# A change to a kernel

A Trainium2 kernel in raw Bass. Each change is traced through the code before it is run; then its result is given, and at the end why.

## The inputs

From the reference program:

~~~python
D_MODEL = 1024
BATCH = 1
SEQ = 1024
DEPTH = 1
DEC_BATCH = 8
DEC_SEQ = 1
PAST_LEN = 8192
PAGE_SIZE = 128
EPS = 1e-6
POOL_GROUPS = 4
POOL_IN = D_MODEL // 2
POOL_GC = POOL_IN // POOL_GROUPS
POOL_OUT_GC = D_MODEL // POOL_GROUPS
POOL_WINDOWS = (2, 4, 8, 16)
POOL_HIST = max(POOL_WINDOWS) - 1
RET_HEADS = 4
RET_DK = D_MODEL // 8
RET_DV = D_MODEL // RET_HEADS
RET_CHUNK = 128
ROPE_BASE = 10000.0
N_GROUPS = 4
EXPERTS_PER_GROUP = 8
N_EXPERTS = N_GROUPS * EXPERTS_PER_GROUP
TOP_K_EXPERT = 2
D_EXPERT = D_MODEL // 4
MOE_BLOCK = 128
QK_W = RET_HEADS * RET_DK
V_W = RET_HEADS * RET_DV
IN_SPLITS = (POOL_IN, POOL_IN + QK_W, POOL_IN + 2 * QK_W, POOL_IN + 2 * QK_W + V_W, POOL_IN + 2 * QK_W + V_W + D_MODEL)
IN_WIDTH = POOL_IN + 2 * QK_W + V_W + 2 * D_MODEL
kernel_name = 'hybrid_pool_retention_hmoe_step'
_drawn_inputs = setup_inputs
def setup_inputs(seed: int = 0) -> dict:
    key = jax.random.key(seed)
    ks = jax.random.split(key, 18)
    def nrm(k, shape, scale):
        return jax.random.normal(k, shape, jnp.float32) * scale
    return {
        'x_prompt': nrm(ks[0], (BATCH, SEQ, D_MODEL), 1.0),
        'x_sample': nrm(ks[1], (DEC_BATCH, DEC_SEQ, D_MODEL), 1.0),
        'state_pool': nrm(ks[2], (DEPTH, DEC_BATCH, POOL_HIST, POOL_IN), 1.0),
        'state_ret': nrm(ks[3], (DEPTH, DEC_BATCH, RET_HEADS, RET_DK, RET_DV), 0.5),
        'g_mix': 1.0 + nrm(ks[4], (DEPTH, D_MODEL), 0.05),
        'w_in': nrm(ks[5], (DEPTH, D_MODEL, IN_WIDTH), D_MODEL ** -0.5),
        'w_pool': nrm(ks[6], (DEPTH, POOL_GROUPS, POOL_GC, POOL_OUT_GC), POOL_GC ** -0.5),
        'pool_scale': 1.0 + nrm(ks[7], (DEPTH, D_MODEL), 0.1),
        'ret_gn': 1.0 + nrm(ks[8], (DEPTH, D_MODEL), 0.05),
        'w_out': nrm(ks[9], (DEPTH, D_MODEL, D_MODEL), D_MODEL ** -0.5),
        'g_ffn': 1.0 + nrm(ks[10], (DEPTH, D_MODEL), 0.05),
        'w_grp': nrm(ks[11], (DEPTH, D_MODEL, N_GROUPS), D_MODEL ** -0.5),
        'w_exp': nrm(ks[12], (DEPTH, D_MODEL, N_GROUPS, EXPERTS_PER_GROUP), D_MODEL ** -0.5),
        'w1': nrm(ks[13], (DEPTH, N_EXPERTS, D_MODEL, D_EXPERT), D_MODEL ** -0.5),
        'w3': nrm(ks[14], (DEPTH, N_EXPERTS, D_MODEL, D_EXPERT), D_MODEL ** -0.5),
        'w2': nrm(ks[15], (DEPTH, N_EXPERTS, D_EXPERT, D_MODEL), D_EXPERT ** -0.5),
        'g_final': 1.0 + nrm(ks[16], (D_MODEL,), 0.05),
    }
def setup_inputs(seed=0):
    import zlib
    import numpy as np
    out = dict(_drawn_inputs(seed))
    spreads = {}
    factors = {}
    for name, (base, spread) in spreads.items():
        noise = np.random.default_rng([zlib.crc32(name.encode()), seed]).standard_normal(out[name].shape)
        drawn = base * np.exp(spread * noise) if base else spread * noise
        out[name] = __import__('jax').numpy.asarray(drawn.astype(out[name].dtype))
    for name, factor in factors.items():
        out[name] = (out[name] * factor).astype(out[name].dtype)
    return out
~~~

## The kernel

This version passes the check below. Parts that the changes do not touch are left out, as marked.

~~~python
from contextlib import ExitStack
import numpy as np
import concourse.bass as bass
from concourse import mybir
F32 = mybir.dt.float32
F32R = mybir.dt.float32r
BF16 = mybir.dt.bfloat16
I32 = mybir.dt.int32
U32 = mybir.dt.uint32
ALU = mybir.AluOpType
ACT = mybir.ActivationFunctionType
AX = mybir.AxisListType.X
P = 128
D = 1024
KT = D // P
SEQ, NB, NTOK = 1024, 8, 1032
NT = 9
CH = SEQ // P
# ... lines 19 to 24 left out
LAST = NTOK - P
Q3 = 96
NE, EPG, FE = 32, 8, 256
SPILL = 16
HELD = 3
SR, SC = 8 * NB, D // 8
NBLK = NE + SPILL
SLOTS = 4
# ... lines 33 to 37 left out
def shape_constants():
    half = P // 2
    freqs = (10000.0 ** (-np.arange(half, dtype=np.float64) / half)).astype(np.float32)
    pos = np.concatenate([np.arange(SEQ), np.full(NB, PAST)]).astype(np.float32)
    ang = (pos[:, None] * freqs[None, :]).astype(np.float32).astype(np.float64)
    cs = np.zeros((P, 2, NTOK), np.float32)
# ... lines 44 to 64 left out
    m[:, IDENT:IDENT + P] = np.eye(P)
# ... lines 66 to 74 left out
    m[:, LIVE:LIVE + 2 * NT] = np.repeat(tok < NTOK, 2, axis=1)
    m[:, QMASK:QMASK + NB * 32] = (np.arange(32)[None, :] == 24 + np.arange(NB)[:, None]).reshape(1, -1)
    m[:, KMASK:KMASK + NB] = i[:, None] % 32 == 24 + np.arange(NB)[None, :]
    return cs, hc, m
IDENT, BEFORE, ONES, PLACE = 0, P, 2 * P, 3 * P
# ... lines 80 to 85 left out
KMASK = QMASK + NB * 32
IOTA = KMASK + NB
MISC = IOTA + SPILL + 4
class Region:
    def __init__(self, nc, start, size):
        self.nc, self.at, self.end, self.where = nc, start, start + size, {}
    def place(self, name, shape, dtype):
        t = self.nc.alloc_sbuf_tensor_at(name, list(shape), dtype, offset=self.at)
        self.where[name] = self.at
        self.at += -(-int(np.prod(shape[1:])) * 4 // 32) * 32
        assert self.at <= self.end, (name, self.at - self.end)
# ... lines 97 to 100 left out
    def do(self, ins):
        ins.then_inc(self.sem, 1)
        self.n += 1
        self.eng.wait_ge(self.sem, self.base + self.n)
        if self.carrier is not None:
            self.eng.sem_inc(self.carrier, 1)
# ... lines 107 to 118 left out
    steps.do(eng.scalar_tensor_tensor(out=t, in0=mean, scalar=EPS, in1=y, op0=ALU.add, op1=ALU.mult))
    steps.do(eng.scalar_tensor_tensor(out=t, in0=t, scalar=-0.5, in1=y, op0=ALU.mult, op1=ALU.mult))
# ... lines 121 to 124 left out
def step_kernel(nc, x_prompt, x_sample, state_pool, state_ret, g_mix, w_in, w_pool, pool_scale, ret_gn,
# ... lines 126 to 131 left out
    mixed_d = nc.dram_tensor("mixed_d", [NTOK, D], F32).ap()
    h2_d = nc.dram_tensor("h2_d", [NTOK, D], F32).ap()
    sum_d = nc.dram_tensor("sum_d", [NTOK, D], F32).ap()
    with ExitStack() as ctx:
        def sem(name):
            return ctx.enter_context(nc.semaphore(name))
        banks = [ctx.enter_context(nc.psum_tensor(f"bank{i}", [P, 512], F32)) for i in range(8)]
# ... lines 139 to 142 left out
        misc = whole.place("misc", [P, MISC], F32)
# ... lines 144 to 146 left out
        hT = [whole.place(n, [P, KT, NTOK], F32R) for n in ("hT_hi", "hT_lo")]
# ... lines 148 to 151 left out
        wvg_raw = nc.alloc_sbuf_tensor_at("wvg_raw", [P, 3, KT, DV], F32, offset=at_vg)
# ... lines 153 to 160 left out
        rb = Region(nc, at_small, whole.end - at_small)
        cs = rb.place("cs", [P, 2, NTOK], F32)
# ... lines 163 to 165 left out
        qT = rb.place("qT", [P, NTOK], F32)
        kT = rb.place("kT", [P, NTOK], F32)
# ... lines 168 to 171 left out
        wp_raw = nc.alloc_sbuf_tensor_at("wp_raw", [P, DV], F32, offset=rb.where["qx0"])
# ... lines 173 to 183 left out
        qm = rb.place("qm", [P, NB, 32], F32)
        ps32 = rb.place("ps32", [P, 32], F32)
        hist = nc.alloc_sbuf_tensor_at("hist", [P, P], F32, offset=rb.where["scm1"])
        kblk = nc.alloc_sbuf_tensor_at("kblk", [P, NB, P], F32R, offset=rb.where["line2"])
        kw = nc.alloc_sbuf_tensor_at("kw", [P, P], F32, offset=rb.where["line2"])
        ks = nc.alloc_sbuf_tensor_at("ks", [P, P], F32R, offset=rb.where["kz0"])
        vs = nc.alloc_sbuf_tensor_at("vs", [P, DV], F32R, offset=rb.where["v0"])
        rot = nc.alloc_sbuf_tensor_at("rot", [P, TC], F32, offset=rb.where["line2"])
        rh = Region(nc, at_hT, 2 * KT * NTOK * 4)
# ... lines 193 to 195 left out
        mi = [nc.alloc_sbuf_tensor_at("mixed_in0", [P, D], F32, offset=at_raw),
# ... lines 197 to 199 left out
        rc = Region(nc, at_small, whole.end - at_small)
        xr = [rc.place(f"x_again{i}", [P, D], F32) for i in range(2)]
        wo_raw = [nc.alloc_sbuf_tensor_at(f"wo_raw{k}", [P, D], F32, offset=at) for k, at in zip(range(3, KT), [
# ... lines 203 to 208 left out
        slot_hot = nc.alloc_sbuf_tensor_at("slot_hot", [P, NT, 2, P], BF16, offset=rc.at)
# ... lines 210 to 214 left out
        planes = nc.alloc_sbuf_tensor_at("planes", [P, NT, 2, 2, NE], BF16, offset=rc.at)
# ... lines 216 to 220 left out
        idx_tok = rc.place("idx_tok", [P, NBLK], I32)
# ... lines 222 to 227 left out
        w_bf = nc.alloc_sbuf_tensor_at("w_bf", [P, 2 * NT], BF16, offset=rc.at)
# ... lines 229 to 231 left out
        both_b = nc.alloc_sbuf_tensor_at("both_b", [P, NT, NE], BF16, offset=rc.at)
        rc.at += NT * NE * 2
        before_b = nc.alloc_sbuf_tensor_at("before_b", [P, NT + 1, NE], BF16, offset=rc.at)
        rc.at += (NT + 1) * NE * 2
        count_b = nc.alloc_sbuf_tensor_at("count_b", [P, 2, P], BF16, offset=rc.at)
        rc.at += 2 * P * 2
        assert rc.at <= whole.end
# ... lines 239 to 241 left out
        for i in range(SLOTS):
# ... lines 243 to 245 left out
            w13_lo.append(nc.alloc_sbuf_tensor_at(f"w13_lo{i}", [P, 2, KT, FE], F32R, offset=r.where[f"w13_{i}"]))
            w2_lo.append(nc.alloc_sbuf_tensor_at(f"w2_lo{i}", [P, 2, D], F32R, offset=r.where[f"w2_{i}"]))
# ... lines 248 to 253 left out
        ov_hot = nc.alloc_sbuf_tensor_at("ov_hot", [P, 2 * NT, P], BF16, offset=rs_.at)
        rs_.at += 2 * NT * P * 2
        ov_planes = nc.alloc_sbuf_tensor_at("ov_planes", [P, 2 * NT, 6 * SPILL], BF16, offset=rs_.at)
        rs_.at += 2 * NT * 6 * SPILL * 2
        assert rs_.at <= rs_.end
        rr = Region(nc, at_rest, at_hT + 2 * KT * NTOK * 4 - at_rest)
        w13_hi = rr.place("w13_hi", [P, KT, 2, FE], F32R)
        w2_hi = rr.place("w2_hi", [P, 4, 512], F32R)
        rx = Region(nc, at_small, whole.end - at_small)
        xg = [(rx if i < SLOTS - 1 else ry).place(f"xg{i}", [P, D], F32) for i in range(SLOTS)]
# ... lines 264 to 270 left out
        w_planes = nc.alloc_sbuf_tensor_at("w_planes", [P, 2 * NT, 3, NE], BF16, offset=rx.where["y1"])
# ... lines 272 to 275 left out
        held = rc.place("held", [P, 2 * NT], F32)
        held_rows = rc.place("held_rows", [P, NT], F32)
        row_pair = rc.place("row_pair", [P, NT], I32)
        row_held = rc.place("row_held", [P, NT], I32)
        assert rc.at <= whole.end
        fin = nc.alloc_sbuf_tensor_at("fin", [P, NT, D], F32, offset=at_W)
        assert at_W + NT * D * 4 <= rm.where["w2_1"]
        at_s = at_W + CH * D * 4
        fin_s = nc.alloc_sbuf_tensor_at("fin_s", [SR, SC], F32, offset=at_s)
# ... lines 285 to 290 stand in the diff
        LOGIT, TABLE, TOTAL = 0, 128, 320
        GROUP = 3 * P
        FIRST = [(j, tc) for tc in range(3) for j in range(3)]
        def group_cols(g):
            return slice(g * GROUP, min((g + 1) * GROUP, NTOK))
# ... lines 296 to 300 left out
        ident = misc[:, IDENT:IDENT + P]
# ... lines 302 to 304 left out
        def sample_cols(which):
            at = 88 + 32 * which
            return hs[:, at:at + HSTEP * KT].rearrange("p (k n) -> p k n", k=KT)[:, :, 0:NB]
# ... lines 308 to 310 left out
        rows_in = [sem(f"rows_in{t}") for t in range(NT)]
        raw_in = [sem(f"raw_in{i}") for i in range(3)]
        misc_in = sem("misc_in")
        gains_in = sem("gains_in")
# ... lines 315 to 329 left out
        y_out, z_out = sem("y_out"), sem("z_out")
        mix_out = [sem(f"mixed_out{i}") for i in range(2)]
        by_pe = {n: sem(n) for n in (
            "xt_mm", "g_col_mm", "uqk_mm", "g_mm", "v_mm", "kt_mm", "sc_mm", "o_mm", "kv_mm", "skv_mm", "so_mm",
            "ht_mm", "ut_mm", "ct_mm", "w_mm", "w_half_mm", "wo_used", "t2_mm", "l_mm", "count_mm", "list_mm",
# ... lines 335 to 340 left out
        by_dve = {n: sem(n) for n in (
# ... lines 342 to 345 left out
            "y_done", "z_done", "rows_known")}
# ... lines 347 to 350 left out
        S = {**by_pe, **by_act, **by_dve, **by_pool, **by_sp}
# ... lines 352 to 357 left out
        def after(n):
            return max(n, 0) + 1 if isinstance(n, int) else n + 1
        def carried(eng, who):
            eng.sem_inc(carrier[who], 1)
# ... lines 362 to 383 left out
        def first_tile(eng, t):
            eng.dma_start(xall[:, t, :], x_p[t * P:(t + 1) * P, :]).then_inc(rows_in[t], 16)
# ... lines 386 to 449 left out
        SUMS = [16 * len(range(i, NE - HELD, 2)) for i in range(2)]
# ... lines 451 to 457 left out
        def spilled(eng, step, build=None, end=None):
            eng.wait_ge(S["spill_known"], after(1))
            many = eng.value_load(spill[0:1, 2 * SPILL:2 * SPILL + 1], min_val=0, max_val=SPILL)
            with eng.If(many > 0):
                if build is not None:
                    build()
                eng.wait_ge(S["spill_built"], after(1))
                with eng.Fori(0, SPILL) as i:
                    live = eng.value_load(spill[0:1, bass.ds(i, 1)], min_val=0, max_val=1)
                    with eng.If(live > 0):
                        step(NE + i, i)
                    eng.nop()
                if end is not None:
                    end()
                eng.nop()
        def held_in(t):
            n = OVER.index(t)
# ... lines 475 to 483 stand in the diff
            return fin_s[:, :] if ORDER[n] == CH else fin[:, ORDER[n], :]
        def gain_of(n):
            return gfin_s[:, :] if ORDER[n] == CH else gfin_b[:, :]
        def rows_of(n):
            return slice(0, SR if ORDER[n] == CH else P)
        def halves_of(n):
            return (slice(0, 512), slice(512, D)) if n == NT - 1 else (slice(0, SC if ORDER[n] == CH else D),)
        def squares_before(b):
            return SQ3 + b + (b > 1)
        def in_parts(rows):
            return rows.rearrange("r (i c) -> (r i) c", c=SC)
# ... lines 495 to 498 left out
        def load_mixed(sp, t):
# ... lines 500 to 503 left out
            if t == CH:
                sp.dma_start(mi[s][0:NB, :], mixed_d[SEQ:NTOK, :]).then_inc(mi_in[s], 16)
            else:
                sp.dma_start(mi[s][:, :], mixed_d[t * P:(t + 1) * P, :]).then_inc(mi_in[s], 16)
        def load_x(sp, t):
# ... lines 509 to 513 left out
            if t == CH:
                sp.dma_start(xr[s][0:NB, :], x_s).then_inc(xr_in[s], 16)
# ... lines 516 to 534 left out
        def router_loads(sp):
            sp.wait_ge(S["skv_mm"], after(4 * H))
            sp.dma_start(gffn_b[:, :], g_ffn[0:1, :].to_broadcast([P, D])).then_inc(route_in, 16)
# ... lines 538 to 541 left out
        def stage_c_sp(sp):
# ... lines 543 to 546 left out
            def weights(b, s, g):
# ... lines 548 to 555 left out
                else:
                    sp.wait_ge(S["up_used"], after(KT * (b - SLOTS + 1)))
                    if not isinstance(b, int):
                        carried(sp, "sp")
# ... lines 560 to 562 left out
                if not is_first(b, SLOTS + 1):
                    sp.wait_ge(S["down_used"], after(4 * (b - SLOTS)))
                    if not isinstance(b, int):
                        carried(sp, "sp")
                down_weights(sp, expert_of((s - 1) % ROUND, g - (s == 0)), (s - 1) % SLOTS)
            sp.dma_start(gfin_b[:, :], g_final.unsqueeze(0).to_broadcast([P, D])).then_inc(gains_in, 16)
# ... lines 569 to 571 left out
            def more(b, i):
                sp.wait_ge(S["down_used"], after(4 * b))
                carried(sp, "sp")
                e = sp.value_load(spill[0:1, bass.ds(i + SPILL, 1)], min_val=0, max_val=NE - 1)
                up_weights(sp, e, 0)
                down_weights(sp, e, 0)
# ... lines 578 to 599 stand in the diff
                    sp.wait_ge(S["y_done"], after(n + 1 + half.start // 512))
                    sp.dma_start(dst[:, half], tile_of(n)[:, half]).then_inc(y_out, 16)
            sp.wait_ge(y_out, 16 * (NT + 1))
        def turned_mixed(t, b):
            return banks[5 if t == 0 and b == 1 else b][:, :]
# ... lines 605 to 611 left out
        def stage_c_act(act):
            def x2_first_half(t):
                act.wait_ge(S["t2_mm"], after(2 * t + 1))
                act.wait_ge(S["l_mm"], after(t - 1))
# ... lines 616 to 704 left out
            def held_read():
                act.wait_ge(S["z_done"], after(HELD))
                act.sem_inc(S["y_ev"], 4)
            def more(b, i):
# ... lines 709 to 719 left out
                y_out_of_psum(b, 0)
            spilled(act, more, held_read)
            act.activation(small[:, EPSC + 1:EPSC + 2], small[:, EPSC:EPSC + 1], ACT.Sqrt)
            for n in range(NT):
                r, t = rows_of(n), ORDER[n]
# ... lines 725 to 736 stand in the diff
                        act.wait_ge(S["sq_done"], after(squares_before(b)))
                        root_of_means(act, a, b).then_inc(S["root_done"], 1)
        def three(pe, out, lhs, rhs, first, last):
            pe.matmul(out, lhs[0], rhs[0], start=first, stop=False)
            pe.matmul(out, lhs[0], rhs[1], start=False, stop=False)
# ... lines 742 to 756 left out
        def stage_c_pe(pe, last_samples):
# ... lines 758 to 794 left out
            def router(t):
# ... lines 796 to 804 left out
                mm.then_inc(S["l_mm"], 1)
# ... lines 806 to 874 left out
            def idle_products(n, bank):
                for i in range(n):
                    pe.matmul(bank[:, 0:2 * P], ident, misc[:, 0:2 * P], start=True, stop=True)
            idle_products(6, banks[3])
            def spill_list():
# ... lines 880 to 884 left out
            def x_over(b, slot, used):
                pe.wait_ge(xg_in[slot], 16 * used)
                view = xg[slot][:, :].rearrange("p (d k) -> p k d", k=KT)
# ... lines 888 to 946 left out
            def more(b, i):
                x_over(b, 0, MAIN_USES[0] + i + 1)
                up(b, 0, 0)
                a_over(b, 0)
                down(b, 0, 0)
            def spill_start():
                pe.wait_ge(S["y_ev"], after(2 * NE))
# ... lines 954 to 959 stand in the diff
        def low_mixed(dve, t):
            s = t % 2
            for b in range(2):
                dve.wait_ge(S["m_hi"], after(2 * t + b + 1))
                at = (slice(None), slice(4 * b, 4 * b + 4), slice(None))
# ... lines 965 to 967 left out
        def low_samples(dve):
            for b in range(2):
# ... lines 970 to 972 left out
                dve.tensor_tensor(own[:, :, 32:32 + NB], turned_b[:, :, 0:NB], own[:, :, 0:NB], ALU.subtract)\
                    .then_inc(S["m_lo"], 1)
        def stage_c_dve(dve, front, finish_samples, finish_samples_rest):
            steps = front
            do = steps.do
            rev4 = misc[:, REV + 4:REV + 8]
            iota, place = misc[:, IOTA:IOTA + SPILL + 4], misc[:, PLACE:PLACE + P]
            goh, eq4, le = pick_s[:, 0:4], pick_s[:, 4:8], pick_s[:, 8:16]
            top8, hots, at8 = pick_s[:, 16:24], pick_s[:, 24:40], pick_s[:, 40:48].bitcast(U32)
            def along(v, n):
                return v.unsqueeze(2).to_broadcast([P, v.shape[1], n])
            def x2_second_half(t):
                dve.wait_ge(S["t2_mm"], after(2 * t + 2))
                dve.wait_ge(S["l_mm"], after(t - 1))
# ... lines 987 to 1012 left out
            def picks(t):
# ... lines 1014 to 1016 left out
                dve.wait_ge(S["l_mm"], after(t + 1))
                do(first_of(lg[:, 0:4], top, eq4, rev4, rank, goh))
                live = misc[:, LIVE + 2 * t:LIVE + 2 * t + 1]
# ... lines 1020 to 1025 left out
                do(dve.tensor_tensor(hots.rearrange("p (j e) -> p j e", j=2), along(at8[:, 0:2], 8),
                                     iota[:, 0:8].unsqueeze(1).to_broadcast([P, 2, 8]), ALU.is_equal))
                if t == CH:
                    do(dve.tensor_scalar(goh, goh, live, None, ALU.mult))
                do(dve.tensor_tensor(chosen[:, 2 * t:2 * t + 2, :].rearrange("p j (g e) -> p j g e", g=4),
                                     goh.unsqueeze(1).unsqueeze(3).to_broadcast([P, 2, 4, 8]),
                                     hots.rearrange("p (j e) -> p j e", j=2).unsqueeze(2).to_broadcast([P, 2, 4, 8]),
# ... lines 1033 to 1035 left out
                dve.tensor_tensor(planes[:, t, 0, :, :], chosen[:, 2 * t:2 * t + 2, :],
                                  along(misc[:, PAIR:PAIR + 2], NE), ALU.mult)
# ... lines 1038 to 1047 left out
            def places(t):
# ... lines 1049 to 1051 left out
                do(dve.tensor_tensor(tmp_pos[:, :, :], chosen[:, 2 * t:2 * t + 2, :],
                                     banks[7][:, at:at + NE].unsqueeze(1).to_broadcast([P, 2, NE]), ALU.mult))
# ... lines 1054 to 1065 left out
            def add_x_samples(n):
# ... lines 1067 to 1070 left out
                dve.tensor_tensor(x2[0:NB, CH, half], banks[4 + n][32:32 + NB, :], x2[0:NB, CH, half], ALU.add)\
# ... lines 1072 to 1075 left out
            for t in range(1, NT):
# ... lines 1077 to 1081 left out
                if t == 1:
# ... lines 1083 to 1086 left out
                    dve.tensor_copy(count_b[:, :, :].rearrange("p a n -> p (a n)"), misc[:, BEFORE:BEFORE + 2 * P])
# ... lines 1088 to 1108 left out
            do(dve.tensor_scalar(idx_tok[:, 0:NE], idx_pair[:, 0:NE], 1, None, ALU.logical_shift_right))
# ... lines 1110 to 1125 left out
            def weight_planes():
# ... lines 1127 to 1135 left out
                dve.tensor_tensor(w_planes[:, :, :, :], chosen[:, :, :].unsqueeze(2).to_broadcast([P, 2 * NT, 3, NE]),
                                  w_split[:, :, :].unsqueeze(3).to_broadcast([P, 2 * NT, 3, NE]), ALU.mult)\
# ... lines 1138 to 1185 left out
            st = Steps(dve, steps_spill)
            thr = misc[:, THR:THR + 8]
            def spill_known():
                dve.wait_ge(S["count_mm"], after(NT + 1))
                st.do(dve.tensor_reduce(most[:, :], banks[7][:, TOTAL:TOTAL + NE], AX, ALU.max))
# ... lines 1191 to 1198 left out
            def whole_rows():
                for b in range(NE - HELD, NE):
                    rows = xg[b % SLOTS]
                    dve.wait_ge(xg_in[b % SLOTS], 16 * (MAIN_USES[b % SLOTS] + 1))
                    if b == NE - HELD:
                        dve.wait_ge(S["y_ev"], after(2 * b + 2))
                        dve.tensor_tensor(rows[:, :], yb[b % 2][:, :], rows[:, :], ALU.add).then_inc(S["z_done"], 1)
# ... lines 1206 to 1212 left out
                    ins.then_inc(S["z_done"], 1)
            def rows_of_held():
                e = [expert_of(b % ROUND, ROUNDS) for b in range(NE - HELD, NE)]
                st.do(dve.tensor_tensor(held[:, :], chosen[:, :, e[0]], chosen[:, :, e[1]], ALU.add))
                for i in e[2:]:
                    st.do(dve.tensor_tensor(held[:, :], held[:, :], chosen[:, :, i], ALU.add))
                st.do(dve.scalar_tensor_tensor(out=held[:, :], in0=pos[:, :], scalar=float(P), in1=held[:, :],
                                               op0=ALU.is_lt, op1=ALU.mult))
                st.do(dve.tensor_tensor(held_rows[:, :], held[:, 0:2 * NT:2], held[:, 1:2 * NT:2], ALU.add))
# ... lines 1222 to 1229 stand in the diff
            rows_of_held()
            def same_rows():
# ... lines 1232 to 1237 stand in the diff
            def spill_list():
                st.do(dve.tensor_tensor(ov_wide[:, :, :], along(banks[7][:, TOTAL:TOTAL + NE], 8),
                                        thr.unsqueeze(1).to_broadcast([P, NE, 8]), ALU.is_gt))
                ov, ovend, ovstart = (ov_vec[:, i, 0:NE] for i in (1, 2, 3))
                q, rem, blk = (ov_vec[:, i, 0:2 * NT] for i in (4, 5, 6))
                st.do(dve.tensor_reduce(ov, ov_wide[:, :, :], AX, ALU.add))
                st.do(dve.tensor_tensor_scan(ovend, misc[:, ONES:ONES + NE], ov, 0.0, ALU.mult, ALU.add))
                st.do(dve.tensor_tensor(ovstart, ovend, ov, ALU.subtract))
                st.do(dve.tensor_tensor(ov_t8[:, :, :], along(pos[:, :], 8), thr.unsqueeze(1).to_broadcast([P, 2 * NT, 8]),
                                        ALU.is_ge))
                st.do(dve.tensor_reduce(q, ov_t8[:, :, :], AX, ALU.add))
                st.do(dve.scalar_tensor_tensor(out=rem, in0=q, scalar=-128.0, in1=pos[:, :], op0=ALU.mult, op1=ALU.add))
                st.do(dve.tensor_tensor(ov_hot[:, :, :], place.unsqueeze(1).to_broadcast([P, 2 * NT, P]), along(rem, P),
                                        ALU.is_equal))
                st.do(dve.tensor_tensor(ov_tmp[:, :, :], chosen[:, :, :], ovstart.unsqueeze(1).to_broadcast([P, 2 * NT, NE]),
                                        ALU.mult))
                st.do(dve.tensor_reduce(blk, ov_tmp[:, :, :], AX, ALU.add))
                st.do(dve.tensor_tensor(blk, blk, q, ALU.add))
                st.do(dve.tensor_scalar(q, q, 1.0, None, ALU.min))
                st.do(dve.tensor_tensor(blk, blk, q, ALU.mult))
                hot = ov_planes[:, :, 0:SPILL]
                st.do(dve.tensor_tensor(hot, iota[:, 1:SPILL + 1].unsqueeze(1).to_broadcast([P, 2 * NT, SPILL]),
                                        along(blk, SPILL), ALU.is_equal))
                st.do(dve.tensor_tensor(ov_planes[:, :, SPILL:2 * SPILL], hot, along(misc[:, PAIR:PAIR + 2 * NT], SPILL),
                                        ALU.mult))
                for i in range(3):
                    st.do(dve.tensor_tensor(ov_planes[:, :, (3 + i) * SPILL:(4 + i) * SPILL], hot,
                                            along(w_split[:, :, i], SPILL), ALU.mult))
                dve.tensor_tensor(ov_planes[:, :, 2 * SPILL:3 * SPILL], hot, along(misc[:, TILE:TILE + 2 * NT], SPILL),
                                  ALU.mult).then_inc(S["spill_hot"], 1)
                st.do(dve.tensor_tensor(ov_w[:, :, :], ovend.unsqueeze(1).to_broadcast([P, SPILL, NE]),
                                        along(iota[:, 0:SPILL], NE), ALU.is_le))
                st.do(dve.tensor_reduce(ov, ov_w[:, :, :], AX, ALU.add) if NE == SPILL else
                      dve.tensor_reduce(ov[:, 0:SPILL], ov_w[:, :, :], AX, ALU.add))
                st.do(dve.tensor_scalar(spill[:, SPILL:2 * SPILL], ov[:, 0:SPILL], NE - 1.0, None, ALU.min))
                st.do(dve.tensor_scalar(spill[:, 0:SPILL], iota[:, 0:SPILL], ovend[:, NE - 1:NE], None, ALU.is_lt))
                dve.wait_ge(S["spill_mm"], after(1))
                gap, pair = ov_vec[:, 0, 0:SPILL], ov_vec[:, 7, 0:SPILL]
                st.do(dve.tensor_reduce(slot_w[:, NE:NBLK], banks[0][:, 3 * SPILL:6 * SPILL]
                                        .rearrange("p (a e) -> p e a", a=3), AX, ALU.add))
                st.do(dve.tensor_scalar(gap, banks[0][:, 0:SPILL], -4096.0, 4096.0, ALU.mult, ALU.add))
                st.do(dve.tensor_scalar(pair, banks[0][:, 2 * SPILL:3 * SPILL], 2.0 * P, None, ALU.mult))
                st.do(dve.tensor_tensor(pair, pair, banks[0][:, SPILL:2 * SPILL], ALU.add))
                st.do(dve.tensor_tensor(idx_pair[:, NE:NBLK], gap, pair, ALU.add))
                st.do(dve.tensor_scalar(idx_tok[:, NE:NBLK], idx_pair[:, NE:NBLK], 1, None, ALU.logical_shift_right))
                dve.sem_inc(S["spill_built"], 1)
            def more(b, i):
                for q in range(UPS):
                    up_low(b, 0, q)
                x_low(b, 0)
                gate(b, 0)
# ... lines 1289 to 1295 stand in the diff
                    dve.scalar_tensor_tensor(out=tile[:, half], in0=tile[:, half], scalar=small[r, RS + n:RS + n + 1],
                                             in1=gain[:, half], op0=ALU.mult, op1=ALU.mult)\
                        .then_inc(S["y_done"], 1)
            dve.wait_ge(gains_in, GAINS)
            for kind, n in TAIL:
# ... lines 1301 to 1306 left out
        def stage_c_pool(pool):
            last_row = pool.alloc_register("last_row")
            pool.reg_mov(last_row, NTOK - 1)
            for t in range(NT):
                s = t % 2
                pool.wait_ge(S["h2_done"], after(t + 1))
                if t == 2:
                    pool.memset(no_row[:, :], 2 * NTOK).then_inc(S["icol_done"], 1)
                    pool.wait_ge(S["icol_done"], after(1))
                    carried(pool, "pool")
                    pool.indirect_dma_start(
                        out=junk_f[:, :], out_offset=None, in_=x_p,
                        in_offset=bass.IndirectOffsetOnAxis(ap=no_row[:, :], axis=0),
                        bounds_check=SEQ - 1, oob_is_err=False).then_inc(x2_out, 16)
                if t == CH:
                    pool.dma_start(h2_d[SEQ:NTOK, :], h2[s][0:NB, :]).then_inc(h2_out[s], 16)
                    pool.dma_start(sum_d[SEQ:NTOK, :], x2[0:NB, t, :]).then_inc(x2_out, 16)
                else:
                    pool.dma_start(h2_d[t * P:(t + 1) * P, :], h2[s][:, :]).then_inc(h2_out[s], 16)
                    pool.dma_start(sum_d[t * P:(t + 1) * P, :], x2[:, t, :]).then_inc(x2_out, 16)
# ... lines 1327 to 1330 left out
            def gather(b, slot, used, index):
                if not is_first(b, SLOTS):
                    pool.wait_ge(xg_in[slot], 16 * (used - 1))
                    carried(pool, "pool")
                    pool.wait_ge(S["xt2_mm"], after(2 * (b - SLOTS + 1)))
                    carried(pool, "pool")
                elif is_first(b, SLOTS) and slot == SLOTS - 1:
                    pool.wait_ge(x2_out, 16 * (NT + 1))
                if is_first(b, SLOTS):
                    index = idx_tok[:, b:b + 1]
                else:
                    pool.tensor_copy(index, idx_tok[:, bass.ds(b, 1)]).then_inc(S["icol_done"], 1)
                    pool.wait_ge(S["icol_done"], after(b - SLOTS + 2))
                    carried(pool, "pool")
                pool.indirect_dma_start(
                    out=xg[slot][:, :], out_offset=None, in_=h2_d,
                    in_offset=bass.IndirectOffsetOnAxis(ap=index, axis=0),
                    bounds_check=last_row, oob_is_err=False).then_inc(xg_in[slot], 16)
            def scatter(b, s, g, index):
# ... lines 1350 to 1352 left out
                elif not is_first(b, 2) and g is not None:
                    sums_before(pool, s, g)
                    carried(pool, "pool")
                pool.wait_ge(S["y_ev"], after(2 * b + 2))
                carried(pool, "pool")
                if is_first(b, SLOTS):
                    index = idx_tok[:, b:b + 1]
                pool.indirect_dma_start(
                    out=sum_d, out_offset=bass.IndirectOffsetOnAxis(ap=index, axis=0),
                    in_=yb[s2][:, :], in_offset=None,
                    bounds_check=last_row, oob_is_err=False, compute_op=ALU.add).then_inc(sum_out[s2], 16)
# ... lines 1364 to 1368 left out
            for b in range(NE - SLOTS, NE - HELD):
                scatter(b, b - ROUND * ROUNDS, ROUNDS, icol[b % ROUND][:, :])
            def indexed(rows):
                return bass.IndirectOffsetOnAxis(ap=rows, axis=0)
            for i in range(2):
                pool.wait_ge(sum_out[i], SUMS[i])
            for b in range(NE - HELD, NE):
                pool.wait_ge(xg_in[b % SLOTS], 16 * MAIN_USES[b % SLOTS])
                pool.wait_ge(S["xt2_mm"], after(2 * b + 2))
# ... lines 1378 to 1411 stand in the diff
        def _(sp):
            begin(sp, by_sp)
            first_tile(sp, 0)
            first_tile(sp, 2)
            first_load(sp, 0)
# ... lines 1417 to 1426 left out
            sp.dma_start(xall[0:P - NB, CH, :], x_p[LAST:SEQ, :]).then_inc(rows_in[CH], 16)
            sp.dma_start(xall[P - NB:P, CH, :], x_s).then_inc(rows_in[CH], 16)
            sp.dma_start(cs[:, :, :], c_cs).then_inc(turns_in, 16)
            sp.dma_start(hc[:, :, :], c_hc).then_inc(heads_in, 16)
            sp.dma_start(misc[:, P:MISC], c_misc[:, P:MISC]).then_inc(heads_in, 16)
# ... lines 1432 to 1435 left out
            sp.dma_start(gn_b[:, :], ret_gn[0:1, :].to_broadcast([P, D])).then_inc(gains_in, 16)
# ... lines 1437 to 1439 left out
            def store_states(h, g):
                sp.wait_ge(S["s_upd"], after(4 * h + g + 1))
                carried(sp, "sp")
                sp.dma_start(states(ret_s, h, g), sst[g % 2][:, :, :]).then_inc(ss_out[g % 2], 16)
            def load_states(h, g):
                if g >= 2:
                    sp.wait_ge(S["so_mm"], after(4 * h + g - 1))
                    carried(sp, "sp")
                    sp.wait_ge(ss_out[g % 2], 32 * h + 16)
                    carried(sp, "sp")
                sp.dma_start(sst[g % 2][:, :, :], states(state_ret, h, g)).then_inc(ss_in[g % 2], 16)
            def tail(h, between):
                between(0)
                sp.wait_ge(S["state_new"], after(8 * h + 8))
                carried(sp, "sp")
# ... lines 1455 to 1465 left out
                for s, v in ((ss_out[0], 32), (ss_out[1], 32), (st_out, 16), (u_out, 32)):
                    sp.wait_ge(s, v * h + v)
                    carried(sp, "sp")
                sp.sem_inc(S["head_stored"], 1)
            def pool_loads(h, first):
                if not first:
                    sp.wait_ge(S["o_mm"], after(8 * h))
                    carried(sp, "sp")
                    sp.wait_ge(S["wp_ready"], after(h))
                    carried(sp, "sp")
                sp.dma_start(hist[0:NB * HIST, :], state_pool[0].rearrange("b r c -> (b r) c")
# ... lines 1477 to 1479 left out
                sp.dma_start(ps_b[:, :], pool_scale[0:1, bass.ds(h * DV, DV)].to_broadcast([P, DV]))\
                    .then_inc(misc_in, 16)
            def head(h, first, last):
# ... lines 1483 to 1497 left out
                if not first:
                    sp.wait_ge(S["so_mm"], after(4 * h))
                    carried(sp, "sp")
# ... lines 1501 to 1503 left out
                carried(sp, "sp")
# ... lines 1505 to 1533 left out
        def _(act):
# ... lines 1535 to 1538 left out
            def square(t):
                act.wait_ge(rows_in[t], 32 if t == CH else 16)
# ... lines 1541 to 1564 left out
            def between_u(n):
# ... lines 1566 to 1574 left out
                elif n == 2:
# ... lines 1576 to 1580 left out
                    act.activation(sample_cols(0), hT[0][:, :, SEQ:NTOK], ACT.Copy)
                    for q in range(6, 10):
                        round_piece(act, q, 0, q)
            def head(h, first, last):
                act.wait_ge(S["v_mm"], after(9 * h))
                for n in range(3):
# ... lines 1587 to 1601 left out
                    else:
                        act.activation(line[0][:, HIST + 2 * TC:HIST + SEQ], bank[:, 0:TC - NB], ACT.Copy)
                        act.activation(line[0][:, HIST + SEQ + HIST:SPAN:16], bank[:, TC - NB:TC], ACT.Copy)\
# ... lines 1605 to 1608 left out
                tail = line[0][:, HIST + SEQ:SPAN].rearrange("p (b s) -> p b s", s=16)
                act.activation(tail[:, :, 0:HIST], banks[4][:, 0:NB * HIST].rearrange("p (b s) -> p b s", b=NB),
# ... lines 1611 to 1659 left out
        def _(pe):
# ... lines 1661 to 1666 left out
            def h_over(g, ks):
                for t in range(3 * g, 3 * g + 3) if g < 2 else (CH, 6, 7):
                    if ks[0] == 0:
                        pe.wait_ge(S["normed"], after((t if g < 2 else CH) + 1))
                    at = (t % 3) * P if t < CH else 2 * P - (P - NB)
# ... lines 1672 to 1709 left out
            def first_products():
                for i, (j, tc) in enumerate(FIRST):
# ... lines 1712 to 1733 left out
                    if i == 6:
                        pe.wait_ge(misc_in, 48)
                        pe.transpose(banks[4][:, 0:NB * HIST], hist[0:NB * HIST, :],
                                     ident[0:NB * HIST, 0:NB * HIST]).then_inc(S["ht_mm"], 1)
            def head(h, first):
                if first:
                    first_products()
                for n in range(9 if not first else 0):
# ... lines 1742 to 1756 left out
                    if n == 7:
                        pe.wait_ge(misc_in, 48 * h + 48)
                        pe.wait_ge(S["kz_ev"], after(9 * h))
                        pe.transpose(banks[4][:, 0:NB * HIST], hist[0:NB * HIST, :],
                                     ident[0:NB * HIST, 0:NB * HIST]).then_inc(S["ht_mm"], 1)
# ... lines 1762 to 1765 left out
                pe.transpose(banks[5][:, P:2 * P], line[0][:, HIST + SEQ:SPAN], ident).then_inc(S["ut_mm"], 1)
# ... lines 1767 to 1861 left out
        def _(dve):
# ... lines 1863 to 1968 left out
            def head(h, first, last):
# ... lines 1970 to 2025 left out
                def pool_means():
# ... lines 2027 to 2039 left out
                    dve.tensor_copy(ps32[:, 24:32], a[:, HIST + SEQ + HIST:SPAN:16]).then_inc(S["pool_ready"], 1)
# ... lines 2041 to 2106 left out
        def _(pool):
            pool.dma_start(misc[:, 0:P], c_misc[:, 0:P]).then_inc(const_in, 16)
            pool.dma_start(gmix[0:KT, :], g_mix[0].rearrange("(k p) -> k p", p=P)).then_inc(const_in, 16)
            begin(pool, by_pool)
            pool.wait_ge(gains_in, 16)
# ... lines 2112 to 2163 left out
~~~

## The check

Each version is built for the chip and then run in the instruction-level simulator with its race detector on. The run must end, and the outputs must be finite and agree with the reference within bounds. A version can fail by a data race, a semaphore race, a deadlock, NaN or inf, wrong values, a read of memory that it has not written, or a refusal by the build. The simulator fills memory that was never written with NaN and refuses most reads of bytes that still belong to an earlier tile.

## Change 1, to the kernel above

~~~diff
--- before.py
+++ after.py
@@ -285,6 +285,9 @@
         gfin_s = nc.alloc_sbuf_tensor_at("gfin_s", [SR, SC], F32, offset=at_s + 4 * SC)
         same_row = nc.alloc_sbuf_tensor_at("same_row", [SR, NB, 8], F32, offset=at_s + 8 * SC)
         row_of = nc.alloc_sbuf_tensor_at("row_of", [SR, NB], F32, offset=at_s + 12 * SC)
+        held_s = nc.alloc_sbuf_tensor_at("held_s", [SR, SC], F32, offset=at_s + 16 * SC)
+        spread = nc.alloc_sbuf_tensor_at("spread", [NB, NB, 8], F32, offset=at_s + 20 * SC)
+        keep = nc.alloc_sbuf_tensor_at("keep", [SR, 2], F32, offset=at_s + 24 * SC)
         SS, MS, RS = 0, 9, 18
         TX = 36
         STAT, MEAN, VAR, GUESS, HALF, TMP, NOW, GCOL, EPSC, GFCOL = 48, 54, 55, 56, 57, 58, 60, 72, 80, 84
@@ -475,9 +478,8 @@
             slot = SLOTS - HELD + n % HELD
             return xg_in[slot], 16 * (MAIN_USES[slot] + 2 + n // HELD)
         SQ2, SQ3, ROOT2, ROOT3 = NT + 1, 2 * NT + 1, 5, 5 + NT
-        AGAIN = (CH, 0, 1)
-        OVER = tuple(t for t in range(CH) if t not in AGAIN)
-        ORDER = (CH, 0, 2, 1, 3, 4, 5, 6, 7)
+        OVER = tuple(range(CH))
+        ORDER = (CH,) + OVER
         NORM_GROUPS = ((0, 2), (2, 4), (4, 6), (6, 9))
         GAINS = 16 * (2 + NB)
         def tile_of(n):
@@ -578,22 +580,24 @@
             def tiles_landed():
                 for t in OVER:
                     sp.wait_ge(rows_in[t], 32)
+                sp.wait_ge(rows_in[CH], 48)
             def tiles_again():
                 sp.wait_ge(S["parts_ready"], after(1))
                 sp.wait_ge(gains_in, GAINS)
                 for t in OVER:
                     sp.dma_start(fin[:, t, :], sum_d[t * P:(t + 1) * P, :]).then_inc(gains_in, 16)
+                sp.dma_start(fin_s[:, :], in_parts(sum_d[SEQ:NTOK, :])).then_inc(gains_in, 16)
             for i in range(2):
                 sp.wait_ge(sum_out[i], SUMS[i])
             for t in OVER:
                 sp.dma_start(fin[:, t, :], sum_d[t * P:(t + 1) * P, :]).then_inc(rows_in[t], 16)
+            sp.dma_start(fin_s[:, :], in_parts(sum_d[SEQ:NTOK, :])).then_inc(rows_in[CH], 16)
             for r in range(NB):
                 sp.dma_start(gfin_s[8 * r:8 * r + 8, :], g_final.rearrange("(i c) -> i c", c=SC)).then_inc(gains_in, 16)
             spilled(sp, more, tiles_landed, tiles_again)
             sp.wait_ge(z_out, 16 * HELD)
-            sp.dma_start(fin_s[:, :], in_parts(sum_d[SEQ:NTOK, :])).then_inc(rows_in[CH], 16)
-            for t in (0, 1):
-                sp.dma_start(fin[:, t, :], sum_d[t * P:(t + 1) * P, :]).then_inc(rows_in[t], 16)
+            sp.wait_ge(rows_in[CH], 48)
+            sp.dma_start(held_s[:, :], in_parts(mixed_d[SEQ:NTOK, :])).then_inc(rows_in[CH], 16)
             for n, t in enumerate(ORDER):
                 dst = y_prompt[0, t * P:(t + 1) * P, :] if t < CH else in_parts(y_sample.rearrange("b o d -> (b o) d"))
                 for half in halves_of(n):
@@ -725,12 +729,12 @@
                 if t in OVER:
                     act.wait_ge(*held_in(t))
                 else:
-                    act.wait_ge(rows_in[t], 48 if t == CH else 32)
+                    act.wait_ge(S["z_done"], after(HELD + 1))
                 act.wait_ge(S["sq_done"], after(squares_before(n)))
                 act.activation(junk_f[r, 0:tile_of(n).shape[1]], tile_of(n), ACT.Square, scale=D ** -0.5,
                                accum_out=small[r, SS + n:SS + n + 1]).then_inc(S["sq_done"], 1)
                 if n == 1:
-                    act.wait_ge(S["l_mm"], after(NT + 1))
+                    act.wait_ge(S["l_mm"], after(NT + 2))
                     act.activation(small[0:SR, SS:SS + 1], banks[4][0:SR, 0:1], ACT.Copy).then_inc(S["sq_done"], 1)
                 for a, b in NORM_GROUPS:
                     if b == n + 1:
@@ -954,6 +958,8 @@
                 spill_list()
             spilled(pe, more, spill_start)
             pe.wait_ge(S["rows_known"], after(2))
+            pe.matmul(banks[4][0:SR, 1:2], spread[:, :, :].rearrange("p r i -> p (r i)"), held_rows[0:NB, CH:NT],
+                      start=True, stop=True).then_inc(S["l_mm"], 1)
             pe.wait_ge(S["sq_done"], after(SQ3 + 1))
             pe.matmul(banks[4][0:SR, 0:1], same_row[:, :, :].rearrange("p r i -> p (r i)"), small[0:SR, SS:SS + 1],
                       start=True, stop=True).then_inc(S["l_mm"], 1)
@@ -1222,8 +1228,8 @@
                 st.do(dve.scalar_tensor_tensor(
                     out=row_pair[:, :], in0=misc[:, TILE:TILE + 2 * NT:2], scalar=2.0 * P,
                     in1=misc[:, PAIR:PAIR + 1].to_broadcast([P, NT]), op0=ALU.mult, op1=ALU.add))
-                st.do(dve.tensor_scalar(held_rows[:, :], held_rows[:, :], -8192.0, 8192.0, ALU.mult, ALU.add))
-                st.do(dve.tensor_tensor(row_pair[:, :], held_rows[:, :], row_pair[:, :], ALU.add))
+                st.do(dve.tensor_scalar(held[:, 0:NT], held_rows[:, :], -8192.0, 8192.0, ALU.mult, ALU.add))
+                st.do(dve.tensor_tensor(row_pair[:, :], held[:, 0:NT], row_pair[:, :], ALU.add))
                 dve.tensor_scalar(row_held[:, :], row_pair[:, :], 1, None, ALU.logical_shift_right)\
                     .then_inc(S["rows_known"], 1)
             whole_rows()
@@ -1232,6 +1238,7 @@
                 dve.wait_ge(S["down_used"], after(4 * (NE - HELD + 1)))
                 st.do(dve.tensor_reduce(row_of[:, :], misc[0:SR, IDENT:IDENT + SR].rearrange("p (r i) -> p r i", i=8),
                                         AX, ALU.add))
+                dve.tensor_copy(spread[:, :, :], misc[0:NB, IDENT:IDENT + NB].unsqueeze(2).to_broadcast([NB, NB, 8]))
                 dve.tensor_copy(same_row[:, :, :], row_of[:, :].unsqueeze(2).to_broadcast([SR, NB, 8]))\
                     .then_inc(S["rows_known"], 1)
             same_rows()
@@ -1289,7 +1296,17 @@
                 a_low(b, 0)
                 for q in range(DOWNS):
                     down_low(b, 0, q)
-            spilled(dve, more, spill_list)
+            def sample_rows():
+                dve.wait_ge(S["l_mm"], after(NT + 1))
+                dve.tensor_copy(keep[:, 0:1], banks[4][0:SR, 1:2])
+                do(dve.tensor_scalar(keep[:, 1:2], banks[4][0:SR, 1:2], -1.0, 1.0, ALU.mult, ALU.add))
+                dve.wait_ge(rows_in[CH], 48)
+                do(dve.tensor_scalar(fin_s[:, :], fin_s[:, :], keep[:, 1:2], None, ALU.mult))
+                dve.wait_ge(rows_in[CH], 64)
+                dve.scalar_tensor_tensor(out=fin_s[:, :], in0=held_s[:, :], scalar=keep[:, 0:1], in1=fin_s[:, :],
+                                         op0=ALU.mult, op1=ALU.add).then_inc(S["z_done"], 1)
+            spilled(dve, more, spill_list, lambda: dve.wait_ge(gains_in, GAINS + 16 * NT))
+            sample_rows()
             def scale_rows(n):
                 r, tile, gain = rows_of(n), tile_of(n), gain_of(n)
                 for half in halves_of(n):
@@ -1378,34 +1395,49 @@
                 pool.indirect_dma_start(out=xg[b % SLOTS][:, :], out_offset=None, in_=sum_d,
                                         in_offset=indexed(idx_tok[:, b:b + 1]),
                                         bounds_check=last_row, oob_is_err=False).then_inc(xg_in[b % SLOTS], 16)
-            for t in OVER:
-                pool.wait_ge(rows_in[t], 32)
+            def rows_back(b, d):
+                pool.indirect_dma_start(out=d, out_offset=indexed(idx_tok[:, b:b + 1]),
+                                        in_=xg[b % SLOTS][:, :], in_offset=None,
+                                        bounds_check=last_row, oob_is_err=False).then_inc(z_out, 16)
             for i, b in enumerate(range(NE - HELD, NE)):
                 pool.wait_ge(S["z_done"], after(i + 1))
-                pool.indirect_dma_start(out=sum_d, out_offset=indexed(idx_tok[:, b:b + 1]),
-                                        in_=xg[b % SLOTS][:, :], in_offset=None,
-                                        bounds_check=last_row, oob_is_err=False).then_inc(z_out, 16)
+                rows_back(b, mixed_d)
             def more(b, i):
                 pool.wait_ge(S["xt2_mm"], after(2 * b))
                 carried(pool, "pool")
                 pool.wait_ge(sum_out[0], SUMS[0] + 16 * (b - NE))
                 carried(pool, "pool")
                 gather(b, 0, MAIN_USES[0] + i + 1, icol[0][:, :])
-                pool.wait_ge(z_out, 16 * HELD)
-                carried(pool, "pool")
                 scatter(b, 0, None, icol[0][:, :])
                 pool.wait_ge(sum_out[0], SUMS[0] + 16 * (b - NE + 1))
                 carried(pool, "pool")
+            def held_to_sums():
+                pool.wait_ge(z_out, 16 * HELD)
+                for t in OVER:
+                    pool.wait_ge(rows_in[t], 32)
+                pool.wait_ge(rows_in[CH], 48)
+                for b in range(NE - HELD, NE):
+                    rows_back(b, sum_d)
+                pool.wait_ge(z_out, 32 * HELD)
             def spill_sums():
+                for b in range(NE - HELD, NE):
+                    pool.indirect_dma_start(out=xg[b % SLOTS][:, :], out_offset=None, in_=sum_d,
+                                            in_offset=indexed(idx_tok[:, b:b + 1]), bounds_check=last_row,
+                                            oob_is_err=False).then_inc(z_out, 16)
+                pool.wait_ge(z_out, 48 * HELD)
+                for b in range(NE - HELD, NE):
+                    rows_back(b, mixed_d)
+                pool.wait_ge(z_out, 64 * HELD)
                 pool.sem_inc(S["parts_ready"], 1)
-                pool.wait_ge(gains_in, GAINS + 16 * len(OVER))
-            spilled(pool, more, end=spill_sums)
+                pool.wait_ge(gains_in, GAINS + 16 * NT)
+            spilled(pool, more, held_to_sums, spill_sums)
             pool.wait_ge(S["rows_known"], after(1))
             pool.wait_ge(z_out, 16 * HELD)
             for t in OVER:
                 landed, count = held_in(t)
                 pool.wait_ge(landed, count - 16)
-                pool.indirect_dma_start(out=fin[:, t, :], out_offset=None, in_=sum_d,
+                pool.wait_ge(rows_in[t], 32)
+                pool.indirect_dma_start(out=fin[:, t, :], out_offset=None, in_=mixed_d,
                                         in_offset=indexed(row_held[:, t:t + 1]),
                                         bounds_check=last_row, oob_is_err=False).then_inc(landed, 16)
         @block.sync
~~~

### Trace

1. The hunks in order.
 - Allocations: `held_s`, `spread`, `keep` at `at_s + 16*SC`, `+20*SC`, `+24*SC`.
 - `AGAIN` goes; `OVER` is tiles 0..7 and `ORDER` is CH,0..7.
 - SP: `fin_s` and tiles 0,1 load before the spill; `held_s` loads from `mixed_d` after it; `rows_in[CH]` goes 32, 48, 64.
 - ACT: row group CH waits `z_done` HELD+1; the `l_mm` wait moves to NT+2.
 - PE: a new product into `banks[4][0:SR,1:2]`, incrementing `l_mm`.
 - DVE: the 8192 formula goes to `held[:,0:NT]`; `spread` is written; `sample_rows` is added, with an end callback on `gains_in`.
 - Pool: held rows scatter to `mixed_d`; `held_to_sums` is new and `spill_sums` gets gathers and scatters; the final gathers read `mixed_d`.

2. Space. SC=128, so `fin_s` is at 0..512 past `at_s`, `gfin_s` 512..1024, `same_row` 1024..1280, `row_of` 1536..1568, `held_s` 2048..2560, `spread` 2560..2816, `keep` 3072..3080. All are disjoint. They lie in the ninth 4096-byte tile of `fin`, which `at_W + NT * D * 4 <= rm.where["w2_1"]` covers and `tile_of` never uses.

3. Are those bytes still weights when they are written? DVE writes `spread` and `row_of` after `down_used >= after(4 * (NE - HELD + 1))`, that is 121 with the base of 1, so block 29 has finished its down products. `keep` comes later. `held_s` lands after `z_out` 48, later again. `fin_s` now lands after only the `sum_out` waits and whatever lines 569 to 571 wait for. `gfin_s`, the adjacent 512 bytes, was already loaded at that point, and so were tiles 6 and 7. The exact layout is left out, so the fence for `fin_s` cannot be quoted fully; its neighbour needs the same one.

4. Tiles 0 and 1 loaded early: could spill weights in slot 0 collide with them? `tiles_landed` waits for `rows_in[t]` 32 for all of `OVER` and 48 for CH before the loop. `tiles_again` reloads everything after `parts_ready`. It adds 8+1 = 9 = NT increments to `gains_in`, matching `GAINS + 16 * NT` on both Pool and DVE.

5. Semaphore `rows_in[CH]`. It is 32 from the start loads, and the `fin_s` load brings 48. SP waits 48 before issuing the `held_s` load, so DVE's wait for 48 can only be met by `fin_s` and its 64 only by both. The Trainium skill's page on DMA warns that two DMAs in flight on one semaphore let early increments fill a count; the added `sp.wait_ge(rows_in[CH], 48)` prevents that.

6. Held rows. The route is DVE `z_done` i+1, then Pool `rows_back(b, mixed_d)`, then `z_out` 48. Are `mixed_d` reads still open? They fed the output product, the router, the experts and so `z_done`, a chain through semaphores. Rows not held keep the earlier mixed values, which are finite, and are multiplied by keep = 0. Padding tokens sit at 2048 or above, beyond `last_row`, and are dropped. Three scatters may be in flight at once, but their tokens must differ: a token held twice would give `1 - 2` in the 8192 formula and a negative index, so the index arithmetic rests on a held count of 0 or 1. The choice in `expert_of` is left out.

7. Final gathers. For n=0..7 the slots are 1,2,3,1,2,3,1,2 and the counts are MAIN_USES+2, +2, +2, +3, +3, +3, +4, +4. Pool waits for count-16 each time, beginning with the MAIN_USES+1 of the held gather, so each slot is a chain. `rows_in[t]` 32 orders the dense load before the row gather, and `z_out` 48 orders the scatter before it. Both write `fin[:, t, :]` in order.

8. `held_rows` formerly became the 8192 form in place; now it keeps 0 or 1. `held` is dead after `held_rows` is formed, so its first nine columns may be overwritten; each `st.do` waits.

9. The new product. lhsT is `spread` [8,64], rhs `held_rows[0:8, 8:9]`, output [64,1], all fp32 from partition 0. `spread[r', r, i]` is ident[r', r], so output row 8r+i is `held_rows[r, 8]`. Samples occupy partitions 0..7 of tile CH, as `h2[s][0:NB, :]` shows, and `in_parts` orders rows as (r i). The values match. The `spread` copy has no increment of its own, but the following `same_row` copy carries `rows_known`; the Trainium skill's page on the tensor engine calls the VectorE queue strict FIFO.

10. Bank 4. The old product waited for `sq_done`; the new one waits only for `rows_known` 2. Without a spill, DVE signals that after `whole_rows`, whose PSUM reads precede it; `held_read` adding 4 to `y_ev` for two blocks agrees with DVE reading blocks 30 and 31, and block 29 is covered by its `y_ev` wait. With a spill, `rows_known` 2 is already met, so the product may follow the last spilled `down` while ACT still runs `y_out_of_psum(b, 0)`. Is that the same bank? The bank of `down` is left out. It needs an expert with more than 128 pairs; 2064 pairs over 32 experts average 64.5, so random inputs make this unlikely.

11. The second product has `start=True` in the same bank at column 0. It clears written-bits only; column 1 is data. Moreover PE waits for `sq_done` SQ3+1, from ACT's first square, which waits for `z_done` HELD+1, signalled after DVE has read column 1. No collision and no cycle.

12. Counts of `l_mm`: nine from the routers, the tenth is the new product (DVE waits after(NT+1)), the eleventh the old one (ACT waits after(NT+2)). `z_done`: three from `whole_rows`, the fourth from `sample_rows`.

13. `sample_rows`. The copy to `keep[:,0:1]` is followed by a waited `do` on `keep[:,1:2]`. `do` belongs to `front`, not to `st`, whose count depends on the spill branch, so the count stays valid when the branch is skipped. `fin_s` becomes fin_s*(1-k) + held_s*k, the intended row choice. The scale step runs in place and is waited for before the add reads it. Each instruction reading PSUM takes one PSUM tensor.

14. Spill paths. `held_to_sums` waits for `rows_in` 32/48 before writing `sum_d`, then `z_out` 96; gathers reach 144, the scatter back 192. The spilled blocks use slot 0 and leave `xg` of slots 1..3 untouched. `parts_ready` follows 192. SP's and Pool's later waits for 48 are already ordered by it. No cycle: SP waits for Pool, and Pool for DVE's earlier `z_done`.

15. Deadlock without a spill: DVE waits for `rows_in[CH]` 64, SP for `z_out` 48, Pool for `z_done` 3, which DVE has already given. PE's product needs only `rows_known`. It closes. `AGAIN` has no printed use left.

16. Weighing. The openings are the bank 4 product after a spill, which needs an unlikely overflow and an unseen bank, the unseen fence of `fin_s`, shared with `gfin_s`, and the left-out `expert_of` of step 6. The riskiest new access is the blended read of `held_s`, closed by `dve.wait_ge(rows_in[CH], 64)` behind SP's wait for 48. The forecast is a pass.

Verdict before the run: it passes the check (chance of passing: 82 in 100).

### Result

The version passed the check. It also gave the right result on a Trainium2 chip.

## Why change 1 passed

A near version deadlocked:

~~~text
DeadlockException: Deadlock detected!
simulate(): machine quiescent with 9 timeline(s) still parked — deadlock:
  Core 0: DVE waits for an instruction of its own.
  The program has branches, so an instruction said to be still to come may never run.
  Core 0: DVE is stuck at I-12760 (EventSemaphore, just before kernel.py:1303): steps_spill (Sem251) is 10 and must be >= 38. DVE I-12761 (TensorScalarPtr, kernel.py:1303) would add 1, but comes 1 instruction after this wait, on the same engine.
[cut]
~~~

From that version to this one:

~~~diff
--- before.py
+++ after.py
@@ -597,4 +597,5 @@
             spilled(sp, more, tiles_landed, tiles_again)
             sp.wait_ge(z_out, 16 * HELD)
+            sp.wait_ge(rows_in[CH], 48)
             sp.dma_start(held_s[:, :], in_parts(mixed_d[SEQ:NTOK, :])).then_inc(rows_in[CH], 16)
             for n, t in enumerate(ORDER):
@@ -1299,7 +1300,7 @@
                 dve.wait_ge(S["l_mm"], after(NT + 1))
                 dve.tensor_copy(keep[:, 0:1], banks[4][0:SR, 1:2])
-                st.do(dve.tensor_scalar(keep[:, 1:2], banks[4][0:SR, 1:2], -1.0, 1.0, ALU.mult, ALU.add))
+                do(dve.tensor_scalar(keep[:, 1:2], banks[4][0:SR, 1:2], -1.0, 1.0, ALU.mult, ALU.add))
                 dve.wait_ge(rows_in[CH], 48)
-                st.do(dve.tensor_scalar(fin_s[:, :], fin_s[:, :], keep[:, 1:2], None, ALU.mult))
+                do(dve.tensor_scalar(fin_s[:, :], fin_s[:, :], keep[:, 1:2], None, ALU.mult))
                 dve.wait_ge(rows_in[CH], 64)
                 dve.scalar_tensor_tensor(out=fin_s[:, :], in0=held_s[:, :], scalar=keep[:, 0:1], in1=fin_s[:, :],
~~~

The place that could most easily break is `sample_rows`, which runs after `spilled(dve, more, spill_list, ...)`. `Steps.do` raises the Python count `self.n` as the code is built and emits `wait_ge(self.sem, self.base + self.n)`. `spill_list` passes 28 instructions through `st.do`, but they sit under `eng.If(many > 0)`. When nothing spills, the count contains those 28 and the semaphore does not.

The near version used `st.do` for the two `tensor_scalar` lines. Its message says `steps_spill` is 10 and must be >= 38; the gap is exactly the 28 skipped increments. The stuck wait is likely the one emitted by the first of them, the `keep[:, 1:2]` line, just before the `fin_s` multiply. The following instruction would add 1, but it stands behind the wait, so DVE never moves.

The passing version writes `do(dve.tensor_scalar(keep[:, 1:2], ...` and `do(dve.tensor_scalar(fin_s[:, :], ...`. `do` is `front.do`, and `spill_list` makes no call through it, so the 28 skipped increments do not enter its target. The helpers that DVE's `more` calls are left out; the pass shows the wait is met on this input. The added `sp.wait_ge(rows_in[CH], 48)` plays no part in the printed DVE wait. The deciding rule comes from the code (`Steps.do` and `spilled`), confirmed by the message's numbers. The taken spill branch with this change: not run, as far as the 10 shows for the near version.

The trace in hindsight. The forecast was right. Step 13 decided it: "`do` belongs to `front`, not to `st`, whose count depends on the spill branch". It did not count the 28 skipped increments. Recounted: the numbers hold, but step 3 is wrong to place the landing of `held_s` after the write of `keep`. Its load waits for `z_out` 48, which needs only the three `z_done` of `whole_rows`, so it may land before DVE writes `spread` or `keep`; the three ranges are disjoint, so nothing breaks. Step 3 rested on left-out lines for the `fin_s` fence, step 6 on the left-out `expert_of` for a held count of 0 or 1, step 10 on the unseen bank of `down`. Step 16 named the `held_s` read as riskiest rather than the step counter. The pass supports steps 3 and 6 for this input; step 10's doubt about bank 4 after a spill stays open, since the near run's count of 10 shows the branch skipped.

To carry over. When an instruction is added after a runtime branch and uses a helper that counts waits while the code is built, check whether that helper also counted instructions inside the branch, and compare the target with the count when the branch is skipped.
